# A change to a kernel

A Trainium2 kernel in Tile for eight cores. Each change is traced through the code before it is run; then its result is given, and at the end why.

## The inputs

From the reference program:

~~~python
D_MODEL = 1024
BATCH = 1
SEQ = 1024
DEPTH = 1
GRID_W = 64
CTX_LEN = 256
ATT_HEADS = 16
ATT_KV_HEADS = 4
ATT_HEAD_DIM = 64
ATT_GROUP = ATT_HEADS // ATT_KV_HEADS
WINDOW = 128
ATT_BLOCK = 128
ROPE_BASE = 10000.0
ATT_SCALE = ATT_HEAD_DIM ** -0.5
ML_HEADS = 4
ML_QK_DIM = 128
ML_V_DIM = 256
ML_CHUNK = 128
D_FF = 2816
CONV_W = 3
EPS = 1e-6
NEG_INF = -1e30
ATT_Q_W = ATT_HEADS * ATT_HEAD_DIM
ATT_KV_W = ATT_KV_HEADS * ATT_HEAD_DIM
ML_QK_W = ML_HEADS * ML_QK_DIM
ML_V_W = ML_HEADS * ML_V_DIM
ML_GATE_W = 2 * 2 * ML_HEADS
IN_SPLITS = (ATT_Q_W, ATT_KV_W, ATT_KV_W, ML_QK_W, ML_QK_W, ML_V_W, ML_V_W, ML_GATE_W, D_MODEL, D_MODEL)
IN_W = ATT_Q_W + 2 * ATT_KV_W + 2 * ML_QK_W + 2 * ML_V_W + ML_GATE_W + 2 * D_MODEL
kernel_name = "hybrid_mlstm_swa_dit_layer"
_drawn_inputs = setup_float32
def setup_float32(seed: int = 0) -> dict:
    key = jax.random.key(0)
    ks = jax.random.split(key, 24)
    f32 = jnp.float32
    def nrm(k, shape, scale):
        return jax.random.normal(k, shape, f32) * scale
    gate_offset = jnp.array([0.0, 3.0], f32).reshape(1, 1, 2, 1)
    return {
        "x": nrm(ks[0], (BATCH, SEQ, D_MODEL), 1.0),
        "c": nrm(ks[1], (BATCH, D_MODEL), 1.0),
        "ctx": nrm(ks[2], (BATCH, CTX_LEN, D_MODEL), 1.0),
        "c_ctx": nrm(ks[3], (D_MODEL,), 1.0),
        "w_mod": nrm(ks[4], (DEPTH, D_MODEL, 6 * D_MODEL), 0.5 * D_MODEL ** -0.5),
        "b_mod": nrm(ks[5], (DEPTH, 6 * D_MODEL), 0.02),
        "norm1_w": 1.0 + nrm(ks[6], (DEPTH, D_MODEL), 0.02),
        "w_in": nrm(ks[7], (DEPTH, D_MODEL, IN_W), D_MODEL ** -0.5),
        "q_norm_w": 1.0 + nrm(ks[8], (DEPTH, ATT_HEAD_DIM), 0.02),
        "k_norm_w": 1.0 + nrm(ks[9], (DEPTH, ATT_HEAD_DIM), 0.02),
        "attn_sink": nrm(ks[10], (DEPTH, ATT_HEADS), 0.5),
        "ml_gate_b": gate_offset + nrm(ks[11], (DEPTH, 2, 2, ML_HEADS), 0.3),
        "ml_norm_w": 1.0 + nrm(ks[12], (DEPTH, ML_V_W), 0.02),
        "w_branch_att": nrm(ks[13], (DEPTH, ATT_Q_W, D_MODEL), ATT_Q_W ** -0.5),
        "w_branch_ml": nrm(ks[14], (DEPTH, ML_V_W, D_MODEL), ML_V_W ** -0.5),
        "w_out": nrm(ks[15], (DEPTH, D_MODEL, D_MODEL), D_MODEL ** -0.5),
        "norm2_w": 1.0 + nrm(ks[16], (DEPTH, D_MODEL), 0.02),
        "w_up": nrm(ks[17], (DEPTH, D_MODEL, 2 * D_FF), D_MODEL ** -0.5),
        "conv_w": nrm(ks[18], (DEPTH, CONV_W, 2 * D_FF), CONV_W ** -0.5),
        "conv_b": nrm(ks[19], (DEPTH, 2 * D_FF), 0.02),
        "w_down": nrm(ks[20], (DEPTH, D_FF, D_MODEL), D_FF ** -0.5),
    }
def setup_float32(seed=0):
    import zlib
    import numpy as np
    out = dict(_drawn_inputs(seed))
    spreads = {}
    factors = {'ctx': 4.151,
     'b_mod': 2.872,
     'norm1_w': 8.0,
     'q_norm_w': 8.0,
     'k_norm_w': 8.0,
     'attn_sink': 8.0,
     'ml_norm_w': 33.067,
     'norm2_w': 8.0,
     'conv_b': 8.0}
    for name, (base, spread) in spreads.items():
        noise = np.random.default_rng([zlib.crc32(name.encode()), seed]).standard_normal(out[name].shape)
        drawn = base * np.exp(spread * noise) if base else spread * noise
        out[name] = jnp.asarray(drawn.astype(out[name].dtype))
    for name, factor in factors.items():
        out[name] = (out[name] * factor).astype(out[name].dtype)
    return out
def setup_inputs():
    return {k: jnp.asarray(v).astype(jnp.bfloat16) for k, v in setup_float32(0).items()}
~~~

## The kernel

This version passes the check below.

~~~python
import numpy as np
import ml_dtypes
from concourse import mybir, bass
BF = mybir.dt.bfloat16
FP = mybir.dt.float16
F32 = mybir.dt.float32
A = mybir.ActivationFunctionType
O = mybir.AluOpType
X = mybir.AxisListType.X
RG = [list(range(8))]
EPS = 1e-6
KS = 1.0 / 16.0
CORES = ("core_a", "core_b", "hbm")
def input_shard_spec():
    return {
        "ctx": (None, CORES, None),
        "attn_sink": (None, CORES),
        "ml_gate_b": (None, None, None, ("core_a", "core_b")),
        "ml_norm_w": (None, CORES),
    }
def _consts():
    eye = np.eye(128, dtype=np.float32)
    blk = np.zeros((128, 128), np.float32)
    blk[:64, :64] = 1.0
    blk[64:, 64:] = 1.0
    perm = np.zeros((128, 128), np.float32)
    for m in range(128):
        if m % 64 < 32:
            perm[m + 32, m] = -1.0
        else:
            perm[m - 32, m] = 1.0
    tok = np.arange(1024)
    inv = 10000.0 ** (-np.arange(16, dtype=np.float32) / 16.0)
    ang = np.concatenate([(tok // 64)[:, None] * inv, (tok % 64)[:, None] * inv], axis=1).astype(np.float32)
    idx = np.arange(128) % 32
    cos = np.cos(ang).T[idx]
    sin = np.sin(ang).T[idx]
    c16 = np.concatenate([blk / 64.0, perm, cos, sin], axis=1).astype(np.float16)
    q = np.arange(128)[:, None]
    k = np.arange(128)[None, :]
    NEG = -1e30
    mL = np.where(k >= q, 0.0, NEG)
    mR = np.where(k <= q, 0.0, NEG)
    cbf = np.concatenate([eye, mL, mR, mL.T, mR.T], axis=1).astype(ml_dtypes.bfloat16)
    pre = np.zeros((128, 42), np.float32)
    pen = np.full((128, 42), NEG, np.float32)
    fo = list(range(10))
    bo = [1, 0] + list(range(9, 1, -1))
    for base, order in ((0, fo), (32, bo)):
        for a in range(10):
            for b in range(a):
                pre[base + order[b], base + order[a]] = 1.0
                pen[base + order[a], base + order[b]] = 0.0
    s = np.arange(128)[:, None]
    t = np.arange(128)[None, :]
    capf = np.where(s <= t, 0.0, NEG)
    capb = np.where(s >= t, 0.0, NEG)
    cf = np.concatenate([eye, pre, pen, capf, capb], axis=1).astype(np.float32)
    return c16, cbf, cf
def kernel(tc, ins, outs):
    nc = tc.nc
    V, S, T, G, SP = nc.vector, nc.scalar, nc.tensor, nc.gpsimd, nc.sync
    pid = SP.partition_id()
    out = outs[0][0]
    n16, nbf, nf = _consts()
    d16 = nc.inline_tensor(n16)
    dbf = nc.inline_tensor(nbf)
    df = nc.inline_tensor(nf)
    def act(o, i, f, **kw):
        return S.activation(o, i, f, **kw)
    w_mod = ins["w_mod"][0].rearrange("(k p) (g n) -> p k g n", p=128, g=6)
    w_in = ins["w_in"][0].rearrange("(k p) n -> p k n", p=128)
    with tc.sbuf_pool(name="pers", bufs=1) as pers, tc.psum_pool(name="ps", bufs=1) as pp:
        def ps(shape, dt=F32, tag="mm", bufs=2):
            return pp.tile(shape, dt, name="ps_" + tag, tag=tag, bufs=bufs)
        def ps2(shape=(128, 2, 512)):
            return pp.tile(list(shape), F32, name="ps_S", tag="S", bufs=2)
        precm = tc.sbuf_pool(name="pre", bufs=1)
        prep = precm.__enter__()
        p1cm = tc.sbuf_pool(name="ph1", bufs=1)
        p1 = p1cm.__enter__()
        p0cm = tc.sbuf_pool(name="ph0", bufs=1, side="right")
        p0 = p0cm.__enter__()
        c16 = p1.tile([128, n16.shape[1]], FP, name="c16")
        cbf = pers.tile([128, nbf.shape[1]], BF, name="cbf")
        idb_t = pers.tile([128, 128], BF, name="idb_t")
        idh_t = p1.tile([128, 128], FP, name="idh_t")
        cf = p1.tile([128, nf.shape[1]], F32, name="cf")
        rowA = p0.tile([32, 128], BF, name="rowA")
        rowB = p0.tile([128, 128], BF, name="rowB")
        rowC = p0.tile([56, 128], BF, name="rowC")
        xo = pers.tile([128, 1024], BF, name="xo")
        xc = p0.tile([32, 1024], BF, name="xc", tag="sq1")
        wm0 = [p0.tile([128, 8, 128], BF, name=f"wm0{g}", tag=("Wga", "Wgm")[g]) for g in range(2)]
        wm1 = [p0.tile([128, 8, 128], BF, name=f"wm1{g}", tag=f"wm1{g % 2}") for g in range(4)]
        hp = pid // 2
        def wt_(nm, n):
            return p0.tile([128, 8, n], BF, name=nm)
        def wl(dst, n, off):
            SP.dma_start(out=dst, in_=w_in[:, :, bass.ds(off, n)])
        xin = ins["x"][0]
        SP.dma_start(out=rowA[0:8, :], in_=ins["c"][0].rearrange("(k p) -> k p", p=128))
        S.dma_start(out=idb_t[:], in_=dbf[:, 0:128])
        S.dma_start(out=rowA[8:16, :], in_=ins["c_ctx"].rearrange("(k p) -> k p", p=128))
        for g in (0, 1):
            SP.dma_start(out=wm0[g][:], in_=w_mod[:, :, g, bass.ds(pid * 128, 128)])
        S.dma_start(out=xo[:], in_=xin[bass.ds(S.partition_id() * 128, 128), :])
        SP.dma_start(out=rowA[24:30, :], in_=ins["b_mod"][0].rearrange("(g n) -> g n", g=6)[:, bass.ds(pid * 128, 128)])
        S.dma_start(out=rowA[16:24, :], in_=ins["norm1_w"][0].rearrange("(k p) -> k p", p=128))
        SP.dma_start(out=rowA[30:31, :], in_=ins["ml_norm_w"][:, :])
        S.dma_start(out=xc[:], in_=ins["ctx"][0])
        wvg = wt_("wvg", 196)
        wg16 = wt_("wg16", 16)
        Wk, Wq, Wmk, Wmq, Wmo, Wga, Wgm = wt_("Wk", 64), wt_("Wq", 128), wt_("Wmk", 128), wt_("Wmq", 128), wt_("Wmo", 128), wt_("Wga", 128), wt_("Wgm", 128)
        wl(wvg[:, :, 0:64], 64, 1280 + hp * 64)
        wl(wvg[:, :, 64:192], 128, 2560 + pid * 128)
        SP.dma_start(out=wg16[:], in_=w_in[:, :, 4608:4624])
        sk = pers.tile([128, 2], BF, name="sk")
        gb = pers.tile([128, 4], BF, name="gb")
        idb = idb_t[:]
        mLb, mRb, mLT, mRT = (cbf[:, 128 * i:128 * i + 128] for i in range(1, 5))
        idh = idh_t[:]
        V.tensor_copy(idh, idb)
        blk = c16[:, 0:128]
        prm = c16[:, 128:256]
        cos, sin = c16[:, 256:1280], c16[:, 1280:2304]
        idf = cf[:, 0:128]
        pre = cf[0:42, 128:170]
        pen = cf[0:42, 170:212]
        capf, capb = cf[:, 212:340], cf[:, 340:468]
        def gate(dst, src):
            G.tensor_copy(dst, src)
        pA = ps([128, 32], BF, "tr", 1)
        T.transpose(pA[:, 0:31], rowA[0:31, :], idb[0:31, 0:31])
        th = pers.tile([128, 16], F32, name="th")
        act(th[:], pA[:, 0:16], A.Tanh, scale=0.5)
        pr = pers.tile([128, 32], F32, name="pr")
        V.tensor_copy(pr[:, 0:31], pA[:, 0:31])
        sc = pers.tile([128, 2, 8], FP, name="sc")
        V.scalar_tensor_tensor(sc[:].rearrange("p a k -> p (a k)"), th[:], 1.0, pr[:, 0:16], O.add, O.mult)
        me = pers.tile([128, 2, 2], F32, name="me")
        pm = ps([128, 2, 2], F32, "tr", 1)
        for g in (0, 1):
            for k in range(8):
                T.matmul(pm[:, g, :], lhsT=wm0[g][:, k, :], rhs=sc[:, :, k], start=k == 0, stop=k == 7)
        for g in (0, 1):
            V.tensor_scalar(me[:, g, :], pm[:, g, :], 0.5, pr[:, 24 + g:25 + g], O.mult, O.add)
        mE = pers.tile([128, 8, 4], F32, name="mE")
        hs = [p0.tile([128, 4, 160], FP, name=f"hs{j}") for j in range(2)]
        hT = [p0.tile([128, 8, 4, 160], FP, name=f"hT{j}") for j in range(2)]
        c1 = tc.collective(replica_groups=RG, shared_outs=[mE[:], hT[0][:], hT[1][:]], sems=3)
        cc1 = c1.__enter__()
        def cast(cc, i, dst, src, pat, wait=True):
            inc = cc.remote_dma_broadcast_einops(dst, src, remote_sem=cc.sems[i], **pat)
            if wait:
                cc.wait_inc(cc.sems[i], inc, acquire=[dst])
            return inc
        cast(cc1, 0, mE[:], me[:].rearrange("p a b -> p (a b)"), dict(repeat="R p f -> S p R f"))
        for w_, n_, off_ in ((Wmk, 128, 2048 + hp * 128), (Wmq, 128, 1536 + hp * 128), (Wk, 64, 1024 + hp * 64), (Wq, 128, pid * 128)):
            gate(w_[0:1, 0, 0:1], me[0:1, 0, 0:1])
            wl(w_[:], n_, off_)
        aE = pers.tile([128, 8, 2], F32, name="aE")
        V.scalar_tensor_tensor(aE[:], mE[:, :, 2:4], 1.0, pr[:, 16:24].unsqueeze(2).to_broadcast([128, 8, 2]), O.add, O.mult)
        st = p0.tile([128, 4], F32, name="st")
        junk = p0.tile([128, 1024], BF, name="junk", tag="sq")
        junk2 = p0.tile([32, 1024], BF, name="junk2", tag="qf")
        eps = pers.tile([128, 1], F32, name="eps")
        V.memset(eps[:], EPS)
        act(junk[:], xo[:], A.Square, accum_out=st[:, 0:1])
        act(junk2[:], xc[:], A.Square, accum_out=st[0:32, 1:2])
        xn = p0.tile([128, 1024], FP, name="xn", tag="t1")
        xcn = p0.tile([32, 1024], FP, name="xcn", tag="t2")
        for c_, n, o_, s_ in ((0, 128, xn, xo), (1, 32, xcn, xc)):
            a_ = st[0:n, 2 + c_:3 + c_]
            act(a_, st[0:n, c_:c_ + 1], A.Abs_reciprocal_sqrt, scale=1.0 / 1024, bias=eps[0:n, :])
            V.tensor_scalar(o_[:], s_[:], a_, None, O.mult)
        for j in range(2):
            pt = ps([128, 4, 160], FP, ("tr", "ta")[j], 1)
            for kk in range(4):
                k = 4 * j + kk
                T.transpose(pt[:, kk, 0:128], xn[:, k * 128:k * 128 + 128], idh)
                T.transpose(pt[:, kk, 128:160], xcn[:, k * 128:k * 128 + 128], idh[0:32, 0:32])
            for kk in range(4):
                k = 4 * j + kk
                V.tensor_scalar(hs[j][:, kk, 0:128], pt[:, kk, 0:128], aE[:, k, 0:1], mE[:, k, 0:1], O.mult, O.add)
                act(hs[j][:, kk, 128:160], pt[:, kk, 128:160], A.Identity, scale=aE[:, k, 1:2], bias=mE[:, k, 1:2])
            inc = cast(cc1, 1 + j, hT[j][:], hs[j][:], dict(repeat="R p k t -> S p R k t"), False)
        for j in range(2):
            cc1.wait_inc(cc1.sems[1 + j], inc, acquire=[hT[j][:]])
        c1.__exit__(None, None, None)
        V.tensor_copy(wvg[:, :, 192:196].unsqueeze(3), wg16[:].rearrange("p k (g h) -> p k g h", h=4)[:, :, :, bass.ds(V.partition_id() // 2, 1)])
        z0 = hT[0][0:1, 0, 0, 0:1]
        gate(cf[0:1, 0:1], z0)
        SP.dma_start(out=cf[:], in_=df[:, :])
        gate(c16[0:1, 0:1], z0)
        SP.dma_start(out=c16[:], in_=d16[:, :])
        gate(cbf[0:1, 0:1], z0)
        SP.dma_start(out=cbf[:], in_=dbf[:, :])
        gate(sk[0:1, 0:1], z0)
        a = ins["attn_sink"][:, :]
        SP.dma_start(out=sk[:], in_=bass.AP(a.tensor, a.offset, [[0, 128], [1, 2]]))
        gate(gb[0:1, 0:1], z0)
        a = ins["ml_gate_b"][:, :, :, :]
        SP.dma_start(out=gb[:], in_=bass.AP(a.tensor, a.offset, [[0, 128], [1, 4]]))
        qkr = pers.tile([2, 128], BF, name="qkr")
        gate(qkr[0:1, 0:1], z0)
        for i, nm in enumerate(("q_norm_w", "k_norm_w")):
            for j in (0, 1):
                SP.dma_start(out=qkr[i:i + 1, 64 * j:64 * j + 64], in_=ins[nm][:, :])
        for w_, off_ in ((Wga, 4624), (Wgm, 5648), (Wmo, 3584)):
            gate(w_[0:1, 0, 0:1], z0)
            wl(w_[:], 128, off_ + pid * 128)
        for g in range(4):
            gate(wm1[g][0:1, 0, 0:1], z0)
            SP.dma_start(out=wm1[g][:], in_=w_mod[:, :, 2 + g, bass.ds(pid * 128, 128)])
        cw = ins["conv_w"][0].rearrange("j (m p) -> (j m) p", p=128)
        gate(rowB[0:1, 0:1], z0)
        SP.dma_start(out=rowB[:], in_=cw[0:128, :])
        gate(rowC[0:1, 0:1], z0)
        SP.dma_start(out=rowC[0:4, :], in_=cw[128:132, :])
        SP.dma_start(out=rowC[4:48, :], in_=ins["conv_b"][0].rearrange("(m p) -> m p", p=128))
        SP.dma_start(out=rowC[48:56, :], in_=ins["norm2_w"][0].rearrange("(m p) -> m p", p=128))
        xh = pers.tile([2, 1024], BF, name="xh")
        gate(xh[0:1, 0:1], z0)
        SP.dma_start(out=xh[0:1, :], in_=xin[bass.ds((pid * 128 + 1023) % 1024, 1), :])
        SP.dma_start(out=xh[1:2, :], in_=xin[bass.ds((pid * 128 + 128) % 1024, 1), :])
        z1 = hT[1][0:1, 0, 0, 0:1]
        wb_ = []
        for i, nm_ in enumerate(("w_branch_att", "w_branch_ml", "w_out")):
            w = prep.tile([128, 8, 1024], BF, name=nm_, tag=f"b{i}")
            gate(w[0:1, 0, 0:1], z1)
            SP.dma_start(out=w[:], in_=ins[nm_][0].rearrange("(k p) n -> p k n", p=128))
            wb_.append(w)
        wba, wbm, wo = wb_
        wup = ins["w_up"][0].rearrange("(k p) n -> p k n", p=128)
        wu = []
        def load_up(pool, c_, src):
            w = pool.tile([128, 8, 2, 256], BF, name=f"wu{c_}")
            if src is not None:
                gate(w[0:1, 0, 0, 0:1], src)
            for z in range(2):
                SP.dma_start(out=w[:, :, z, :], in_=wup[:, :, 2816 * z + 256 * c_:2816 * z + 256 * c_ + 256])
            wu.append(w)
        NPRE = 8
        def hx(k, n):
            return hT[k // 4][:, 4 * n:4 * n + 4, k % 4, 0:128]
        hC = p0.tile([128, 8, 8, 32], FP, name="hC")
        for j in range(2):
            for kk in range(4):
                (V if kk % 2 else G).tensor_copy(hC[:, 4 * j + kk], hT[j][:, :, kk, 128:160])
        def hc(k):
            return hC[:, k].rearrange("p r t -> p (r t)")
        def htl(k, j):
            if j < 2:
                return hC[:, k, 4 * j:4 * j + 4, :].rearrange("p r t -> p (r t)")
            return hT[k // 4][:, j - 2, k % 4, 0:128]
        mL = pers.tile([128, 8, 4], F32, name="mL")
        par = pers.tile([128, 186], F32, name="par")
        cvw = par[:, 0:132].rearrange("p (j m) -> p j m", j=3)
        cvb = par[:, 132:176]
        n2w = par[:, 176:184]
        qw8 = pers.tile([128, 1], F32, name="qw8")
        kw1 = par[0:64, 185:186]
        hw = pers.tile([128, 1], F32, name="hw")
        V.tensor_scalar(hw[:], pr[:, 30:31], 0.5, None, O.mult)
        def params():
            pB = ps([128, 256], BF, "tr", 1)
            T.transpose(pB[:, 184:186], qkr[:], idb[0:2, 0:2])
            V.tensor_copy(par[:, 184:186], pB[:, 184:186])
            V.tensor_scalar(qw8[:], par[:, 184:185], 0.125, None, O.mult)
        def params2():
            pB = ps([128, 256], BF, "tr", 1)
            T.transpose(pB[:, 0:128], rowB[:], idb)
            T.transpose(pB[:, 128:184], rowC[:], idb[0:56, 0:56])
            V.tensor_copy(par[:, 0:184], pB[:, 0:184])
        idf2 = pers.tile([128, 128], F32, name="idf2")
        V.tensor_copy(idf2[:], idf)
        def latemod():
            pm2 = ps([128, 4, 2], F32, "tr", 1)
            for g in range(4):
                for k in range(8):
                    T.matmul(pm2[:, g, :], lhsT=wm1[g][:, k, :], rhs=sc[:, :, k], start=k == 0, stop=k == 7)
            ml_ = pers.tile([128, 4], F32, name="ml_")
            V.scalar_tensor_tensor(ml_[:], pm2[:, :, 0], 0.5, pr[:, 26:30], O.mult, O.add)
            incs[5] = cast(cc2, 5, mL[:], ml_[:], dict(repeat="R p f -> S p R f"), False)
        send = p1.tile([128, 5, 1026], BF, name="send")
        G.memset(send[:, :, 0:1], 0.0)
        G.memset(send[:, :, 1025:1026], 0.0)
        gath = [pers.tile([128, 8, 130], BF, name=f"gath{i}") for i in range(5)]
        c2 = tc.collective(replica_groups=RG, shared_outs=[g[:] for g in gath] + [mL[:]], sems=6)
        cc2 = c2.__enter__()
        incs = {}
        def a2a(types):
            for i in types:
                b = send[:, i, :]
                win = bass.AP(b.tensor, b.offset, [list(b.ap[0]), [128, 8], [1, 130]])
                incs[i] = cast(cc2, i, gath[i][:], win, dict(rearrange="R p S f -> S p R f"), False)
        def proj(p, w, m):
            for n in range(2):
                for k in range(8):
                    T.matmul(p[0:m, n, :].rearrange("p (a b) -> p a b", a=4), lhsT=w[:, k, 0:m], rhs=hx(k, n), start=k == 0, stop=k == 7)
        def gates_gen():
            for i, w in enumerate((Wga, Wgm, Wmo)):
                for n in range(2):
                    p = ps([128, 512])
                    for k in range(8):
                        T.matmul(p[:].rearrange("p (a b) -> p a b", a=4), lhsT=w[:, k, :], rhs=hx(k, n), start=k == 0, stop=k == 7)
                    t_ = p0.tile([128, 512], F32, name="tg", tag="tg", bufs=2)
                    act(t_[:], p[:], A.Tanh, scale=0.5)
                    h_ = 0.5 if i < 2 else hw[:]
                    (V if i == 2 else G).tensor_scalar(send[:, i, 1 + 512 * n:513 + 512 * n], t_[:], h_, h_, O.mult, O.add)
                    yield
            a2a((0, 1, 2))
            yield
            params2()
            yield
            latemod()
            yield
        qA = p1.tile([66, 2, 1024], FP, name="qA")
        kA = p1.tile([66, 1280], FP, name="kA")
        G.memset(kA[64:66, :], 1.0)
        def norm_all():
            items = ((Wq, 128, qw8[:], False), (Wk, 64, kw1, False), (Wk, 64, kw1, True))
            sqs, qfs = [], []
            for i, (w, m, wgt, ctx) in enumerate(items):
                n_ = 256 if ctx else 1024
                p = ps2()
                if ctx:
                    for k in range(8):
                        T.matmul(p[0:m, 0, 0:256], lhsT=w[:, k, 0:m], rhs=hc(k), start=k == 0, stop=k == 7)
                else:
                    proj(p, w, m)
                pf = p[:].rearrange("p a b -> p (a b)")
                sq = p0.tile([128, n_], FP, name=f"sq{i}", tag="sq" if i == 0 else f"sq{i}")
                act(sq[0:m, :], pf[0:m, 0:n_], A.Square)
                qf = p0.tile([128, n_], FP, name=f"qf{i}", tag="qf" if i == 0 else f"qf{i}")
                V.tensor_scalar(qf[0:m, :], pf[0:m, 0:n_], wgt, None, O.mult)
                sqs.append(sq)
                qfs.append(qf)
                yield
            for i, (w, m, wgt, ctx) in enumerate(items):
                n_ = 256 if ctx else 1024
                sq, qf = sqs[i], qfs[i]
                def mm(l, src):
                    q2 = ps2()
                    for a_ in range(0, n_, 512):
                        b_ = min(n_, a_ + 512)
                        T.matmul(q2[0:m, a_ // 512, 0:b_ - a_], lhsT=l[0:m, 0:m], rhs=src[0:m, a_:b_], start=True, stop=True)
                    return q2[:].rearrange("p a b -> p (a b)")
                p2 = mm(blk, sq)
                rs = p0.tile([128, 1024], F32, name="rs")
                act(rs[0:m, 0:n_], p2[0:m, 0:n_], A.Abs_reciprocal_sqrt, bias=eps[0:m, :])
                if not ctx:
                    p3 = mm(prm, qf)
                    t1 = p0.tile([128, 1024], FP, name="t1")
                    t2 = p0.tile([128, 1024], FP, name="t2")
                    V.tensor_tensor(t1[0:m, :], qf[0:m, :], cos[0:m, :], O.mult)
                    V.tensor_tensor(t2[0:m, :], p3[0:m, :], sin[0:m, :], O.mult)
                    V.tensor_tensor(t1[0:m, :], t1[0:m, :], t2[0:m, :], O.add)
                    qf = t1
                yield
                if i == 0:
                    for h in range(2):
                        V.tensor_tensor(qA[0:64, h, :], qf[64 * h:64 * h + 64, :], rs[64 * h:64 * h + 64, :], O.mult)
                else:
                    V.tensor_tensor(kA[0:64, 1024:1280] if ctx else kA[0:64, 0:1024], qf[0:64, 0:n_], rs[0:64, 0:n_], O.mult)
                yield
        skf = p1.tile([128, 2], F32, name="skf")
        nmx = p1.tile([128, 8, 2], F32, name="nmx")
        es = p1.tile([128, 8, 2], F32, name="es")
        hl = p1.tile([128, 8, 2, 2], FP, name="hl")
        def smax(b, h):
            lo_, hi_ = max(b - 1, 0), min(b + 1, 7)
            nk = (hi_ - lo_ + 1) * 128
            half = (nk + 256) // 2
            k0 = lo_ * 128
            pss = ps2()
            ql = qA[0:64, h, 128 * b:128 * b + 128]
            lm, rm = lo_ < b, hi_ > b
            T.matmul(pss[:, 0, 0:half], lhsT=ql, rhs=kA[0:64, k0:k0 + half], start=True, stop=False)
            if lm:
                T.matmul(pss[:, 0, 0:128], lhsT=idb, rhs=mLb, start=False, stop=not rm)
            if nk == 384:
                T.matmul(pss[:, 0, 256:320], lhsT=idb, rhs=mRb[:, 0:64], start=False, stop=True)
                T.matmul(pss[:, 1, 0:64], lhsT=ql, rhs=kA[0:64, k0 + 320:k0 + 384], start=True, stop=False)
                T.matmul(pss[:, 1, 0:64], lhsT=idb, rhs=mRb[:, 64:128], start=False, stop=True)
                T.matmul(pss[:, 1, 64:320], lhsT=ql, rhs=kA[0:64, 1024:1280], start=True, stop=True)
            else:
                if rm:
                    T.matmul(pss[:, 0, 128:256], lhsT=idb, rhs=mRb, start=False, stop=True)
                T.matmul(pss[:, 1, 0:256], lhsT=ql, rhs=kA[0:64, 1024:1280], start=True, stop=True)
            V.tensor_reduce(nmx[:, b, h:h + 1], pss[:, :, 0:half], mybir.AxisListType.XY, O.max)
        def maxrows(b0):
            s_ = slice(b0, b0 + 4)
            skb = skf[:].unsqueeze(1).to_broadcast([128, 4, 2])
            V.tensor_tensor(nmx[:, s_], nmx[:, s_], skb, O.max)
            V.tensor_tensor(es[:, s_], skb, nmx[:, s_], O.subtract)
            act(es[:, s_], es[:, s_], A.Exp)
            V.tensor_scalar(hl[:, s_, :, 0], nmx[:, s_], -1.0, None, O.mult)
            V.scalar_tensor_tensor(hl[:, s_, :, 1], nmx[:, s_], -1.0, hl[:, s_, :, 0], O.mult, O.subtract)
            pt = ps([128, 2, 4, 128], FP, "ta", 1)
            for h in range(2):
                for b in range(4):
                    T.transpose(pt[64:66, h, b, :], hl[:, b0 + b, h, :], idh)
            act(qA[64:66, :, 128 * b0:128 * b0 + 512], pt[64:66].rearrange("p h b t -> p h (b t)"), A.Copy)
        def block(b):
            lo_, hi_ = max(b - 1, 0), min(b + 1, 7)
            tiles = [(128 * t_, t_ + 2, (mLT if t_ < b else mRT if t_ > b else None)) for t_ in range(lo_, hi_ + 1)]
            tiles += [(1024, 0, None), (1152, 1, None)]
            PT = p1.tile([128, 2, 5, 128], FP, name="PT", bufs=2)
            nt = len(tiles)
            for h in range(2):
                pT = ps2([128, 8, 128])
                for i, (ko, _, msk) in enumerate(tiles):
                    T.matmul(pT[:, i, :], lhsT=kA[:, ko:ko + 128], rhs=qA[:, h, 128 * b:128 * b + 128], start=True, stop=msk is None)
                    if msk is not None:
                        T.matmul(pT[:, i, :], lhsT=idb, rhs=msk, start=False, stop=True)
                act(PT[:, h, 0:nt], pT[:, 0:nt], A.Exp)
                yield
            pav = ps([128, 2, 65], F32, "ta", 1)
            for h in range(2):
                for i, (_, vj, _) in enumerate(tiles):
                    T.matmul(pav[:, h, :], lhsT=PT[:, h, i, :], rhs=vx[:, vj, :], start=i == 0, stop=i == nt - 1)
            dn = p1.tile([128, 2], F32, name="dna", bufs=2)
            V.tensor_tensor(dn[:], pav[:, :, 64], es[:, b], O.add)
            V.reciprocal(dn[:], dn[:])
            ao = p1.tile([128, 2, 64], BF, name="ao", bufs=2)
            V.tensor_tensor(ao[:], pav[:, :, 0:64], dn[:].unsqueeze(2).to_broadcast([128, 2, 64]), O.mult)
            yield
            pt = ps([128, 128], BF, "ta", 1)
            T.transpose(pt[:], ao[:].rearrange("p h d -> p (h d)"), idb)
            act(send[:, 3, 1 + 128 * b:129 + 128 * b], pt[:], A.Copy)
            yield
        def att1_gen():
            params()
            yield from norm_all()
        def att_gen():
            V.tensor_copy(skf[:], sk[:])
            for b in range(4):
                for h in range(2):
                    smax(b, h)
                    yield
            maxrows(0)
            for b in range(4):
                for h in range(2):
                    smax(b + 4, h)
                    yield
                yield from block(b)
            maxrows(4)
            yield
            for b in range(4, 8):
                yield from block(b)
            a2a((3,))
        vx = p1.tile([128, 10, 65], FP, name="vx")
        mvx = p1.tile([128, 10, 129], FP, name="mvx")
        gc = p1.tile([128, 10, 4], F32, name="gc")
        G.memset(vx[:, :, 64:65], 1.0)
        G.memset(mvx[:, :, 128:129], 1.0)
        for j2 in range(5):
            p = ps2()
            for i in range(2):
                for k in range(8):
                    T.matmul(p[:, i, 0:196], lhsT=htl(k, 2 * j2 + i), rhs=wvg[:, k, :], start=k == 0, stop=k == 7)
            s_ = slice(2 * j2, 2 * j2 + 2)
            act(vx[:, s_, 0:64], p[:, :, 0:64], A.Copy)
            V.tensor_copy(mvx[:, s_, 0:128], p[:, :, 64:192])
            V.tensor_tensor(gc[:, s_, :], p[:, :, 192:196], gb[:].unsqueeze(1).to_broadcast([128, 2, 4]), O.add)
        mq = p1.tile([128, 1024], FP, name="mq")
        mk = p1.tile([128, 1280], FP, name="mk")
        KSC = (128.0 ** -0.5) * KS
        p = ps([128, 512])
        for k in range(8):
            T.matmul(p[:, 0:256], lhsT=Wmk[:, k, :], rhs=hc(k), start=k == 0, stop=k == 7)
        act(mk[:, 0:256], p[:, 0:256], A.Copy, scale=KSC)
        for w, dst, scl in ((Wmk, mk[:, 256:1280], KSC), (Wmq, mq[:], 1.0)):
            p = ps2()
            proj(p, w, 128)
            act(dst, p[:].rearrange("p a b -> p (a b)"), A.Copy, scale=scl)
        def ml_gen():
            gi = p1.tile([128, 2, 42], F32, name="gi")
            V.memset(gi[:], 0.0)
            for d in range(2):
                V.tensor_copy(gi[:, :, 32 * d:32 * d + 10], gc[:, :, 2 * d:2 * d + 2].rearrange("p j g -> p g j"))
            pg = ps([42, 2, 128], F32, "tr", 1)
            for g in range(2):
                T.transpose(pg[:, g, :], gi[:, g, :], idf)
            gr = p1.tile([42, 2, 128], F32, name="gr")
            V.tensor_copy(gr[:], pg[:])
            yield
            ir, fr = gr[:, 0, :], gr[:, 1, :]
            yield
            lf = p1.tile([42, 128], F32, name="lf")
            act(lf[:], fr, A.Abs)
            act(lf[:], lf[:], A.Exp, scale=-1.0)
            act(lf[:], lf[:], A.Ln, bias=1.0)
            V.scalar_tensor_tensor(lf[:], fr, 0.0, lf[:], O.min, O.subtract)
            col = p1.tile([42, 8], F32, name="col")
            V.tensor_reduce(col[:, 0:1], lf[:], X, O.add)
            pc = ps([128, 64], F32, "tr", 1)
            T.matmul(pc[0:42, 0:1], lhsT=pre, rhs=col[:, 0:1], start=True, stop=True)
            V.tensor_copy(col[:, 1:2], pc[0:42, 0:1])
            yield
            one = p1.tile([42, 128], F32, name="one")
            V.memset(one[:], 1.0)
            Fr = p1.tile([42, 128], F32, name="Fr")
            Mr = p1.tile([42, 128], F32, name="Mr")
            g_ = p1.tile([42, 128], F32, name="g_")
            V.memset(Fr[:], 0.0)
            V.memset(Mr[:], 0.0)
            yield
            def rev(t_, lo_):
                b = t_[lo_:lo_ + 10, :]
                return bass.AP(b.tensor, b.offset + 127, [list(b.ap[0]), [-1, 128]])
            V.tensor_tensor_scan(Fr[0:10, :], one[0:10, :], lf[0:10, :], col[0:10, 1:2], O.mult, O.add)
            V.tensor_tensor_scan(rev(Fr, 32), rev(one, 32), rev(lf, 32), col[32:42, 1:2], O.mult, O.add)
            V.tensor_tensor(g_[:], ir, Fr[:], O.subtract)
            V.tensor_reduce(col[:, 2:3], g_[:], X, O.max)
            yield
            pc2 = ps([128, 64], F32, "tr", 1)
            T.matmul(pc2[0:42, 0:42], lhsT=col[:, 2:3].to_broadcast([42, 42]), rhs=idf[0:42, 0:42], start=True, stop=True)
            yield
            tmp = p1.tile([42, 42], F32, name="tmp")
            V.tensor_tensor(tmp[:], pc2[0:42, 0:42], pen, O.add)
            V.tensor_reduce(col[:, 3:4], tmp[:], X, O.max)
            V.tensor_scalar(col[:, 3:4], col[:, 3:4], 0.0, None, O.max)
            V.tensor_tensor(col[:, 4:5], col[:, 3:4], col[:, 2:3], O.max)
            V.tensor_tensor_scan(Mr[0:10, :], g_[0:10, :], g_[0:10, :], col[0:10, 3:4], O.max, O.max)
            V.tensor_tensor_scan(rev(Mr, 32), rev(g_, 32), rev(g_, 32), col[32:42, 3:4], O.max, O.max)
            V.tensor_tensor(col[:, 5:6], col[:, 3:4], col[:, 4:5], O.subtract)
            act(col[:, 5:6], col[:, 5:6], A.Exp)
            yield
            rw = p1.tile([42, 3, 128], F32, name="rw")
            V.tensor_scalar(rw[:, 0, :], g_[:], col[:, 3:4], None, O.subtract)
            V.tensor_scalar(rw[:, 1, :], g_[:], col[:, 4:5], None, O.subtract)
            act(rw[:, 1, :], rw[:, 1, :], A.Exp)
            V.tensor_tensor(rw[:, 2, :], Fr[:], Mr[:], O.add)
            act(rw[:, 2, :], rw[:, 2, :], A.Exp, scale=-1.0)
            nm = p1.tile([42, 128], F32, name="nm")
            V.tensor_scalar(nm[:], Mr[:], -1.0, col[:, 3:4], O.mult, O.add)
            nmh = p1.tile([42, 2, 128], FP, name="nmh")
            V.tensor_copy(nmh[:, 0, :], nm[:])
            V.tensor_tensor(nmh[:, 1, :], nm[:], nmh[:, 0, :], O.subtract)
            yield
            pcol = ps([128, 3, 42], F32, "tr", 1)
            for i in range(3):
                T.transpose(pcol[:, i, :], rw[:, i, :], idf[0:42, 0:42])
            cl = p1.tile([128, 4, 42], F32, name="cl")
            V.tensor_copy(cl[:, 0:2, :], pcol[:, 0:2, :])
            V.tensor_scalar(cl[:, 2, :], pcol[:, 2, :], KS, None, O.mult)
            yield
            pdc = ps([128, 64], F32, "tr", 1)
            T.matmul(pdc[:, 0:42], lhsT=col[:, 5:6].to_broadcast([42, 128]), rhs=idf[0:42, 0:42], start=True, stop=True)
            V.tensor_copy(cl[:, 3, :], pdc[:, 0:42])
            ktok = p1.tile([128, 2, 10, 128], FP, name="ktok")
            for j in range(10):
                yield
                pt = ps([128, 128], FP, "tr", 1)
                T.transpose(pt[:], mk[:, 128 * j:128 * j + 128], idh)
                for d in range(2):
                    if (d == 0 and j == 9) or (d == 1 and j == 2):
                        continue
                    w_ = cl[:, 1, 32 * d + j:32 * d + j + 1]
                    if d == 0:
                        V.tensor_scalar(ktok[:, d, j, :], pt[:], w_, None, O.mult)
                    else:
                        act(ktok[:, d, j, :], pt[:], A.Copy, scale=w_)
            Ch = p1.tile([128, 2, 10, 129], FP, name="Ch")
            Cm = [p1.tile([128, 129], F32, name=f"Cm{d}") for d in range(2)]
            orders = (list(range(10)), [1, 0] + list(range(9, 1, -1)))
            for i in range(9):
                yield
                for d in range(2):
                    j, nx = orders[d][i], orders[d][i + 1]
                    pu = ps([128, 512])
                    T.matmul(pu[:, 0:129], lhsT=ktok[:, d, j, :], rhs=mvx[:, j, :], start=True, stop=True)
                    if i == 0:
                        V.tensor_copy(Cm[d][:], pu[:, 0:129])
                    else:
                        V.scalar_tensor_tensor(Cm[d][:], Cm[d][:], cl[:, 3, 32 * d + j:32 * d + j + 1], pu[:, 0:129], O.mult, O.add)
                    if i >= 1:
                        G.tensor_copy(Ch[:, d, nx, :], Cm[d][:])
            Pm = p1.tile([128, 2, 8, 128], FP, name="Pm")
            qs = p1.tile([128, 2, 1024], FP, name="qs")
            for h2 in range(2):
                yield
                pS = ps([128, 4, 128])
                for i in range(4):
                    j = 4 * h2 + i
                    T.matmul(pS[:, i, :], lhsT=mk[:, 256 + 128 * j:384 + 128 * j], rhs=mq[:, 128 * j:128 * j + 128], start=True, stop=True)
                for d in range(2):
                    yield
                    pb = ps([128, 4, 128])
                    for i in range(4):
                        r_ = 32 * d + 2 + 4 * h2 + i
                        e_ = idh[0:42, r_:r_ + 1].to_broadcast([42, 128])
                        for z in range(2):
                            T.matmul(pb[:, i, :], lhsT=e_, rhs=nmh[:, z, :], start=z == 0, stop=z == 1)
                    wb = p1.tile([128, 512], FP, name="wb", bufs=2)
                    act(wb[:], pb[:].rearrange("p a b -> p (a b)"), A.Exp)
                    V.tensor_tensor(qs[:, d, 512 * h2:512 * h2 + 512], mq[:, 512 * h2:512 * h2 + 512], wb[:], O.mult)
                    D = p1.tile([128, 4, 128], F32, name="D")
                    for i in range(4):
                        r_ = 32 * d + 2 + 4 * h2 + i
                        V.scalar_tensor_tensor(D[:, i, :], pb[:, i, :], cl[:, 0, r_:r_ + 1], capf if d == 0 else capb, O.add, O.min)
                    act(D[:], D[:], A.Exp)
                    V.tensor_tensor(Pm[:, d, 4 * h2:4 * h2 + 4, :], pS[:], D[:], O.mult)
            for j4 in range(2):
                ho = p1.tile([128, 4, 2, 129], F32, name="ho")
                for i in range(4):
                    j = 4 * j4 + i
                    po = ps([128, 2, 129])
                    for d in range(2):
                        T.matmul(po[:, d, :], lhsT=Pm[:, d, j, :], rhs=mvx[:, j + 2, :], start=True, stop=False)
                        T.matmul(po[:, d, :], lhsT=qs[:, d, 128 * j:128 * j + 128], rhs=Ch[:, d, j + 2, :], start=False, stop=True)
                    act(ho[:, i], po[:], A.Copy)
                    yield
                dn = p1.tile([128, 4, 2], F32, name="dn", bufs=2)
                V.scalar_tensor_tensor(dn[:], ho[:, :, :, 128], -1.0, ho[:, :, :, 128], O.mult, O.max)
                for d in range(2):
                    c_ = 32 * d + 2 + 4 * j4
                    V.tensor_tensor(dn[:, :, d], dn[:, :, d], cl[:, 2, c_:c_ + 4], O.max)
                V.reciprocal(dn[:], dn[:])
                pt = ps([128, 4, 128], BF, "tr", 1)
                for i in range(4):
                    h1 = p1.tile([128, 128], F32, name="h1", bufs=2)
                    V.tensor_scalar(h1[:], ho[:, i, 0, 0:128], dn[:, i, 0:1], None, O.mult)
                    h2_ = p1.tile([128, 128], BF, name="h2_", bufs=2)
                    V.scalar_tensor_tensor(h2_[:], ho[:, i, 1, 0:128], dn[:, i, 1:2], h1[:], O.mult, O.add)
                    T.transpose(pt[:, i, :], h2_[:], idb)
                    yield
                act(send[:, 4, 1 + 512 * j4:513 + 512 * j4], pt[:].rearrange("p a b -> p (a b)"), A.Copy)
            a2a((4,))
        def drive(gens, until):
            gens = [[g, w, 0.0] for g, w in gens]
            for e in gens:
                if e[0] in run:
                    e[2] = run[e[0]]
            while any(e[0] in until for e in gens):
                x_ = min(gens, key=lambda e: e[2])
                x_[2] += x_[1]
                try:
                    next(x_[0])
                except StopIteration:
                    gens.remove(x_)
        run = {}
        gm_, g1_, g2_, g3_ = ml_gen(), att1_gen(), att_gen(), gates_gen()
        for _ in range(9):
            next(gm_)
        drive([(g1_, 1.0), (g3_, 1.0)], (g1_, g3_))
        p0cm.__exit__(None, None, None)
        pre2cm = tc.sbuf_pool(name="pre2", bufs=1, side="right")
        pre2 = pre2cm.__enter__()
        for c_ in range(NPRE):
            load_up(pre2, c_, None)
        drive([(gm_, 0.0), (g2_, 1.0)], (gm_, g2_))
        for i in (0, 1, 2, 5, 4, 3):
            cc2.wait_inc(cc2.sems[i], incs[i], acquire=[mL[:] if i == 5 else gath[i][:]])
        c2.__exit__(None, None, None)
        p1cm.__exit__(None, None, None)
        with tc.sbuf_pool(name="ph2", bufs=1) as p2:
            for c_ in range(NPRE, 11):
                load_up(p2, c_, None)
            NW = 130
            xT = p2.tile([128, 8, NW], F32, name="xT")
            pt = ps([128, 8, 128], BF, "tr", 1)
            for k in range(8):
                T.transpose(pt[:, k, :], xo[:, 128 * k:128 * k + 128], idb)
            V.tensor_copy(xT[:, :, 1:129], pt[:])
            pt = ps([128, 8, 2], BF, "tr", 1)
            for k in range(8):
                T.transpose(pt[:, k, :], xh[:, 128 * k:128 * k + 128], idb[0:2, 0:2])
            V.tensor_copy(xT[:, :, 0:1], pt[:, :, 0:1])
            V.tensor_copy(xT[:, :, 129:130], pt[:, :, 1:2])
            gaW, gmW, moW, atW, htW = (g[:] for g in gath)
            sq2 = p2.tile([128, 8, NW], BF, name="sq2")
            V.tensor_tensor(sq2[:], htW, htW, O.mult)
            rr = p2.tile([128, 4, NW], F32, name="rr")
            oneb = p2.tile([128, 128], BF, name="oneb")
            V.memset(oneb[:], 1.0)
            for hh in range(2):
                p = ps([128, 2, NW])
                for q_ in range(2):
                    for z in range(2):
                        T.matmul(p[:, q_, :], lhsT=oneb[:], rhs=sq2[:, 4 * hh + 2 * q_ + z, :], start=z == 0, stop=z == 1)
                act(rr[:, 2 * hh:2 * hh + 2, :], p[:], A.Abs_reciprocal_sqrt, scale=1.0 / 256, bias=eps[:])
            hn = p2.tile([128, 8, NW], BF, name="hn")
            for z in range(2):
                V.tensor_tensor(hn[:, z::2, :], htW[:, z::2, :], rr[:], O.mult)
            V.tensor_tensor(hn[:], hn[:], moW, O.mult)
            yT = p2.tile([128, 8, NW], BF, name="yT")
            for m in range(8):
                pa = ps([128, 2, NW])
                for i, (w, src) in enumerate(((wba, atW), (wbm, hn[:]))):
                    for k in range(8):
                        T.matmul(pa[:, i, :], lhsT=w[:, k, 128 * m:128 * m + 128], rhs=src[:, k, :], start=k == 0, stop=k == 7)
                y1 = p2.tile([128, NW], F32, name="y1", bufs=2)
                y2 = p2.tile([128, NW], F32, name="y2", bufs=2)
                V.tensor_tensor(y1[:], pa[:, 0, :], gaW[:, m, :], O.mult)
                V.tensor_tensor(y2[:], pa[:, 1, :], gmW[:, m, :], O.mult)
                G.tensor_tensor(yT[:, m, :], y1[:], y2[:], O.add)
            xm = p2.tile([128, 8, NW], F32, name="xm")
            sq3 = p2.tile([128, 8, NW], BF, name="sq3")
            pn = ps([128, NW], F32, "tr", 1)
            for m in range(8):
                p = ps([128, NW])
                for k in range(8):
                    T.matmul(p[:], lhsT=wo[:, k, 128 * m:128 * m + 128], rhs=yT[:, k, :], start=k == 0, stop=k == 7)
                V.scalar_tensor_tensor(xm[:, m, :], p[:], mL[:, m, 0:1], xT[:, m, :], O.mult, O.add)
                act(sq3[:, m, :], xm[:, m, :], A.Square)
            for m in range(8):
                T.matmul(pn[:], lhsT=oneb[:], rhs=sq3[:, m, :], start=m == 0, stop=m == 7)
            r2 = p2.tile([128, NW], F32, name="r2")
            act(r2[:], pn[:], A.Abs_reciprocal_sqrt, scale=1.0 / 1024, bias=eps[:])
            a2 = p2.tile([128, 8], F32, name="a2")
            V.scalar_tensor_tensor(a2[:], mL[:, :, 2], 1.0, n2w, O.add, O.mult)
            h2T = p2.tile([128, 8, NW], BF, name="h2T")
            for m in range(8):
                hm = p2.tile([128, NW], F32, name="hm", bufs=3)
                V.scalar_tensor_tensor(hm[:], xm[:, m, :], a2[:, m:m + 1], r2[:], O.mult, O.mult)
                act(h2T[:, m, :], hm[:], A.Identity, bias=mL[:, m, 1:2])
            pidv = V.partition_id()
            with tc.If(pidv == 0):
                V.memset(h2T[:, :, 0:1], 0.0)
            with tc.If(pidv == 7):
                V.memset(h2T[:, :, 129:130], 0.0)
            aT = p2.tile([128, 22, 128], BF, name="aT")
            wd = []
            wdv = ins["w_down"][0].rearrange("(k p) n -> p k n", p=128)
            for i in range(3):
                w = prep.tile([128, 8, 1024], BF, name=f"wd{i}", tag=f"b{i}")
                n_ = 8 if i < 2 else 6
                SP.dma_start(out=w[:, 0:n_, :], in_=wdv[:, 8 * i:8 * i + n_, :])
                wd.append(w)
            xt = p2.tile([128, 8, 128], F32, name="xt")
            g2r = p2.tile([128, 8, 128], F32, name="g2r")
            for c_ in range(11):
                if c_ == 5:
                    for i in range(2):
                        p = ps([128, 4, 128])
                        for m in range(4):
                            T.matmul(p[:, m, :], lhsT=mL[:, 4 * i + m, 3:4].to_broadcast([128, 128]), rhs=idf2[:], start=True, stop=True)
                        V.tensor_copy(g2r[:, 4 * i:4 * i + 4, :], p[:])
                    for i in range(2):
                        p = ps([128, 4, 128])
                        for m in range(4):
                            T.transpose(p[:, m, :], xm[:, 4 * i + m, 1:129], idf2[:])
                        V.tensor_copy(xt[:, 4 * i:4 * i + 4, :], p[:])
                wt = wu[c_]
                pu = ps2()
                u = p2.tile([128, 2, 2, NW], FP, name="u", bufs=2)
                for z in range(2):
                    for q_ in range(2):
                        for k in range(8):
                            T.matmul(pu[:, z, NW * q_:NW * q_ + NW], lhsT=wt[:, k, z, 128 * q_:128 * q_ + 128], rhs=h2T[:, k, :], start=k == 0, stop=k == 7)
                    act(u[:, z].rearrange("p a b -> p (a b)"), pu[:, z, 0:2 * NW], A.Copy)
                cv = [p2.tile([128, 2, 2, 128], FP, name=f"cv{j}", bufs=2) for j in range(3)]
                for z in range(2):
                    for q_ in range(2):
                        mi = 22 * z + 2 * c_ + q_
                        act(cv[1][:, z, q_, :], pu[:, z, NW * q_ + 1:NW * q_ + 129], A.Identity, scale=cvw[:, 1, mi:mi + 1], bias=cvb[:, mi:mi + 1])
                        V.tensor_scalar(cv[0][:, z, q_, :], u[:, z, q_, 0:128], cvw[:, 0, mi:mi + 1], None, O.mult)
                        V.tensor_scalar(cv[2][:, z, q_, :], u[:, z, q_, 2:130], cvw[:, 2, mi:mi + 1], None, O.mult)
                G.tensor_tensor(cv[0][:], cv[0][:], cv[2][:], O.add)
                V.tensor_tensor(cv[1][:], cv[1][:], cv[0][:], O.add)
                sl = p2.tile([128, 2, 128], FP, name="sl", bufs=2)
                act(sl[:], cv[1][:, 1], A.Silu)
                V.tensor_tensor(aT[:, 2 * c_:2 * c_ + 2, :], sl[:], cv[1][:, 0], O.mult)
            fin = p2.tile([128, 4, 256], BF, name="fin")
            allo = [pre2.tile([128, 8, 512], BF, name=f"allo{i}", tag=f"wu{i}") for i in range(2)]
            c3 = tc.collective(replica_groups=RG, shared_outs=[a_[:] for a_ in allo], sems=2)
            cc3 = c3.__enter__()
            xt4 = xt[:].rearrange("p a b -> p (a b)").rearrange("p (q f) -> p q f", q=4)
            g24 = g2r[:].rearrange("p a b -> p (a b)").rearrange("p (q f) -> p q f", q=4)
            for q in range(4):
                p = ps([128, 256])
                for k in range(22):
                    T.matmul(p[:], lhsT=aT[:, k, :], rhs=wd[k // 8][:, k % 8, 256 * q:256 * q + 256], start=k == 0, stop=k == 21)
                ft = p2.tile([128, 256], F32, name="ft", bufs=2)
                V.tensor_tensor(ft[:], p[:], g24[:, q], O.mult)
                V.tensor_tensor(fin[:, q], ft[:], xt4[:, q], O.add)
                if q % 2:
                    incs[q // 2] = cast(cc3, q // 2, allo[q // 2][:], fin[:, q - 1:q + 1].rearrange("p q f -> p (q f)"), dict(repeat="R p f -> S p R f"), False)
            for h in range(2):
                cc3.wait_inc(cc3.sems[h], incs[h], acquire=[allo[h][:]])
                SP.dma_start(out=out.rearrange("(r p) f -> p r f", p=128)[:, :, 512 * h:512 * h + 512], in_=allo[h][:])
            c3.__exit__(None, None, None)
        pre2cm.__exit__(None, None, None)
        precm.__exit__(None, None, None)
~~~

## The check

Each version is built for the chip and then run in the instruction-level simulator with its race detector on. The run must end, and the outputs must be finite and agree with the reference within bounds. A version can fail by a data race, a semaphore race, a deadlock, NaN or inf, wrong values, a read of memory that it has not written, or a refusal by the build. The simulator fills memory that was never written with NaN and refuses most reads of bytes that still belong to an earlier tile. Tile gives a tile its slot at its first write; tiles of one tag take their slots in the order in which the code first writes them, while other ready work may be reordered; a deadlock over slots is found when the kernel is built.

## Change 1, to the kernel above

~~~diff
--- before.py
+++ after.py
@@ -1,6 +1,7 @@
 import numpy as np
 import ml_dtypes
 from concourse import mybir, bass
+from concourse.libnrt import PhysicalAddress, get_dma_mask_from_physical, logical_to_physical_core_id
 BF = mybir.dt.bfloat16
 FP = mybir.dt.float16
 F32 = mybir.dt.float32
@@ -769,6 +770,16 @@
             allo = [pre2.tile([128, 8, 512], BF, name=f"allo{i}", tag=f"wu{i}") for i in range(2)]
             c3 = tc.collective(replica_groups=RG, shared_outs=[a_[:] for a_ in allo], sems=2)
             cc3 = c3.__enter__()
+            def to_first(h):
+                src = fin[:, 2 * h:2 * h + 2].rearrange("p q f -> p (q f)")
+                for arm in tc.SwitchCoreId([mybir.EngineType.Pool], n=128):
+                    rank = arm.logical % 8
+                    dst = PhysicalAddress.from_phys(logical_to_physical_core_id(arm.logical - rank))
+                    mask = get_dma_mask_from_physical(arm.pa.phys, dst.phys)
+                    cc3.remote_dma(allo[h][:, rank, :], src, remote_sem=cc3.sems[h], pid=dst.pnc, routing_id=dst.rid, dma_engine_mask=mask)
+                    if rank == 0:
+                        total = sum(bin(get_dma_mask_from_physical(logical_to_physical_core_id(arm.logical + r), dst.phys)).count("1") for r in range(8))
+                        cc3.wait_inc(cc3.sems[h], total, acquire=[allo[h][:]])
             xt4 = xt[:].rearrange("p a b -> p (a b)").rearrange("p (q f) -> p q f", q=4)
             g24 = g2r[:].rearrange("p a b -> p (a b)").rearrange("p (q f) -> p q f", q=4)
             for q in range(4):
@@ -779,10 +790,10 @@
                 V.tensor_tensor(ft[:], p[:], g24[:, q], O.mult)
                 V.tensor_tensor(fin[:, q], ft[:], xt4[:, q], O.add)
                 if q % 2:
-                    incs[q // 2] = cast(cc3, q // 2, allo[q // 2][:], fin[:, q - 1:q + 1].rearrange("p q f -> p (q f)"), dict(repeat="R p f -> S p R f"), False)
-            for h in range(2):
-                cc3.wait_inc(cc3.sems[h], incs[h], acquire=[allo[h][:]])
-                SP.dma_start(out=out.rearrange("(r p) f -> p r f", p=128)[:, :, 512 * h:512 * h + 512], in_=allo[h][:])
+                    to_first(q // 2)
+            with tc.If(pid == 0):
+                for h in range(2):
+                    SP.dma_start(out=out.rearrange("(r p) f -> p r f", p=128)[:, :, 512 * h:512 * h + 512], in_=allo[h][:])
             c3.__exit__(None, None, None)
         pre2cm.__exit__(None, None, None)
         precm.__exit__(None, None, None)
~~~

### Trace

1. Hunks, in order.
 - The import adds `PhysicalAddress`, `get_dma_mask_from_physical` and `logical_to_physical_core_id`.
 - `to_first(h)` is defined after `cc3 = c3.__enter__()`. It touches `fin`, `allo[h]`, `cc3.sems[h]` and a Pool-only switch of 128 arms.
 - The q loop calls `to_first(q // 2)` in place of the broadcast `cast(cc3, ...)`. `incs[0]` and `incs[1]` are no longer overwritten.
 - The final loop loses its unconditional `cc3.wait_inc` on two semaphores. Its two output DMAs go under `with tc.If(pid == 0)`.

2. Names. `tc.SwitchCoreId`, `arm.logical`, `arm.pa.phys`, `dst.pnc` and `dst.rid` are library names whose bodies are not printed. `mybir` is imported, and `cc3` and `allo` are bound before the function is called. `fin` is created just above `allo`. No name in the kernel's own scope is missing.

3. Shapes. For q = 1, `to_first(0)` takes `fin[:, 0:2]`, which is [128, 2, 256], rearranged to [128, 512] BF. For q = 3, `to_first(1)` takes `fin[:, 2:4]`, also [128, 512]. The old slices `fin[:, q - 1:q + 1]` gave the same ranges. The destination `allo[h][:, rank, :]` is a [128, 512] piece of [128, 8, 512], with rank in 0..7. In bytes the piece is 1024 per partition at offset 1024 × rank, so rank 7 ends at 8192, the tile's end. Dtypes match, so no cast is asked of the DMA. Both ends are SBUF, with the partition in dim 0.

4. Arms by hand.
 - Logical 0: rank 0, destination core 0, slot 0, then the wait.
 - Logical 3: rank 3, destination `logical_to_physical_core_id(0)`, slot 3, no wait.
 - Logical 7: rank 7, destination core 0, slot 7.
 - Logical 127: rank 7, destination core 120; it is not entered by a group of cores 0 to 7.
 The eight slots on core 0 are disjoint, so the eight remote writes never overlap.

5. Does core 0 wait for the right count? The sender gives `dma_engine_mask=mask`, with the mask taken from its own physical core to `dst`. The wait sums the popcount of that same function over r = 0..7, with the same destination. The Trainium skill's DMA page says a DMA's semaphore counts the engines that finish, each posting its strongly ordered +1 after its own data. That agrees with one increment per mask bit. If the call posts 16 whatever the mask, the count would disagree. The body of `remote_dma` is unseen, so this remains the open assumption here. The author sums the bits explicitly rather than using a returned value, which fits a per-engine count.

6. Can another increment satisfy the wait early? `sems[0]` receives only the eight h = 0 transfers and `sems[1]` only the eight h = 1 transfers. Each wait asks for the whole sum on its own semaphore. A partial set cannot reach that sum while every mask's contribution is included. Core 0's own transfer uses the same semaphore and is included as r = 0.

7. Can the wait on Pool stall the group? Core 0 issues its h = 0 send and then waits for seven others. Each of the others reaches its h = 0 send after its own q = 1 matmul and its VectorE operations on `fin`, none of which needs anything from core 0 after `c2`. Cores 1 to 7 have no `wait_inc` in their arms of `to_first`, so they go on to h = 1. On core 0, q = 2 and q = 3 need PE, VectorE and `fin`. The Pool wait holds none of these. Pool's own earlier work, `G.tensor_tensor(cv[0][:], ...)`, precedes the sends in data order. No cycle is formed among the printed operations.

8. May a peer write into core 0's `allo` before it is free? `allo0` and `allo1` share tags `wu0` and `wu1` in `pre2`, last read by the matmuls of c_ = 0 and c_ = 1. `shared_outs=[a_[:] for a_ in allo]` still names both tiles to the collective, and the peers wait for a collective's ready signals. The tiles and their slots are the same as before. What changes is that the send and the wait are traced inside switch arms. By c_ = 10 the old `wu` readers precede `aT` completion, so no slot is held by later work.

9. Does SP read `allo` after the wait? `wait_inc(..., acquire=[allo[h][:]])` marks a write of the whole tile in the rank 0 arm. The SP DMA reads `allo[h][:]` in full, so Tile orders it after the switch. `pid` comes from `SP.partition_id()`, so the condition lives on the engine that issues the DMA. On core 0 the taken arm contains the wait, and the read follows it. Cores 1 to 7 take an arm without a wait and also skip the DMA, so they read nothing unlanded.

10. Sixteen arms have rank 0, so `wait_inc` is traced sixteen times per semaphore. If the builder adds expected values across arms, later arms would ask for more. Logical 0 is the first rank 0 arm, and it is the one that a group of cores 0 to 7 executes, so a growing Python count would not raise its own target. How `c3.__exit__` treats semaphores left at zero on cores 1 to 7 is not printed.

11. Output coverage. Previously every core wrote all 1024 rows of `out`. Now only pid 0 does, in two column halves: 0..511 and 512..1023. With r = 0..7 and p = 0..127, row 128r + p comes from slot r, so core 0's output is complete. Cores 1 to 7 leave `out` untouched. If the check reads each core's copy, those bytes are unwritten and show as NaN. If it takes the first core's copy, nothing is missing. `input_shard_spec` says nothing about outputs, and the printed text does not decide it.

12. Source lifetime. `fin[:, 0:2]` is read by the h = 0 send while VectorE writes `fin[:, 2]` and `fin[:, 3]`. These ranges are disjoint, and `fin` is written once per column group.

13. Weighing. No printed order is broken, and the counts agree under the per-engine reading. The riskiest new access is SP's read of `allo[h]` on core 0, closed by `cc3.wait_inc(cc3.sems[h], total, acquire=[allo[h][:]])`. The remaining danger is outside the printed lines: unwritten outputs on cores 1 to 7 (NaN) would rank first, then a semaphore or count mismatch (hang). The forecast is a pass, held with moderate confidence.

Verdict before the run: it passes the check (chance of passing: 57 in 100).

### Result

The version passed the check.

## Why change 1 passed

A near version read memory that it had not written, or went out of bounds:

~~~text
concourse.bass_interp.WorkerFailure: Worker process crashed during simulation: 5 (exit code 1)
Worker 5 raised RuntimeError: Attempt to read data for sbuf tensor allo0_2560 (id: 276) accessed memory that's potentially conflicting with
- wu0_765 (line 239, id: 110)
~~~

From that version to this one:

~~~diff
--- before.py
+++ after.py
@@ -792,6 +792,7 @@
                 if q % 2:
                     to_first(q // 2)
-            for h in range(2):
-                SP.dma_start(out=out.rearrange("(r p) f -> p r f", p=128)[:, :, 512 * h:512 * h + 512], in_=allo[h][:])
+            with tc.If(pid == 0):
+                for h in range(2):
+                    SP.dma_start(out=out.rearrange("(r p) f -> p r f", p=128)[:, :, 512 * h:512 * h + 512], in_=allo[h][:])
             c3.__exit__(None, None, None)
         pre2cm.__exit__(None, None, None)
~~~

The easiest place to break is the read of `allo[h]` by the output DMA. After the change only rank 0's `allo` is a destination: every core sends to `dst`, the first core, and only the rank 0 arm has `cc3.wait_inc(cc3.sems[h], total, acquire=[allo[h][:]])`. On cores 1 to 7 nothing writes `allo0` or `allo1`; their slots, under tags `wu0` and `wu1`, still hold the weights loaded by `load_up`.

The line `with tc.If(pid == 0):` confines the read to the core whose tiles are filled. The near version lacked it, and its message names the pair on worker 5: a read of `allo0_2560` conflicting with `wu0_765`, the earlier tile of that slot. Rank 4 has no write into its own `allo0`. The first core's read stays ordered although `wait_inc` executes nothing itself: later reads of the acquired buffer wait for the announced count. This read stands after the switch, so it waits for the largest count over the arms, and the join pads each arm that announced less up to it; on the first core the sum of the eight mask counts is therefore always included. On cores 1 to 7 the padding meets the count with no data landed, so the wait alone does not protect a read there. The eight slots `allo[h][:, rank, :]` are disjoint.

The rule, from the message and the check's text: the simulator refuses most reads of bytes that still belong to an earlier tile, this output DMA's among them. The old kernel was protected by its broadcast, which filled every core's `allo`.

On a chip. No chip run of this version is shown, and a pass in the simulator leaves that open.

The trace in hindsight. Step 9 decided it: cores 1 to 7 "also skip the DMA, so they read nothing unlanded".

Step 7 is false where it says core 0 issues its send "and then waits for seven others" and speaks of "The Pool wait": by default `wait_inc` executes nothing and holds no engine; later accesses of `allo[h]` wait. Its conclusion of no cycle stands. Step 9 places the wait in the taken arm in the same way; it falls on the output DMA after the join, and the order it claims for core 0 holds. Step 10 is false where it has only the taken arm's count matter and the semaphores of cores 1 to 7 left at zero: after the join the largest count over the arms is waited for, and the join pads the other arms up to it.

The pass settles, for the simulator, the mask count of step 5, the sixteen rank 0 arms of step 10, and the unwritten outputs of cores 1 to 7 in step 11. Steps 5, 10 and 11 leaned on unprinted library bodies or on how outputs are compared.

To carry over. When a broadcast to all cores becomes a send to one, check that every later read of the receive tile is limited to that core, since on the others the slot still holds its earlier tile.
